# A change to a kernel

A Trainium2 kernel in Tile. Each change is traced through the code before it is run; then its result is given, and at the end why.

## The inputs

From the reference program:

~~~python
D_MODEL = 1024
BATCH = 1
SEQ = 512
DEPTH = 1
D_MIX = D_MODEL
D_SSM = D_MIX // 2
SSM_GROUP = 16
N_SSM_GROUPS = D_SSM // SSM_GROUP
SSM_STATE = 64
D_ATTN = D_MIX - D_SSM
HEAD_DIM = 64
N_HEADS = D_ATTN // HEAD_DIM
N_KV_HEADS = 2
KV_REP = N_HEADS // N_KV_HEADS
D_KV = N_KV_HEADS * HEAD_DIM
D_IN = D_SSM + D_ATTN + 2 * D_KV
WINDOW = 128
BLOCK = WINDOW
ROPE_THETA = 500000.0
ROPE_DIM = HEAD_DIM // 4
D_FF = ((8 * D_MODEL // 3 + 255) // 256) * 256
RES_HALF = 0.5
EPS = 1e-6
NEG_INF = -1e30
DT_MIN = 1e-3
DT_MAX = 1e-1
kernel_name = "hymba_s5_swa_sink_macaron"
F32 = jnp.float32
~~~

The reference program's inputs, by name, type and shape:

~~~text
x: float32 [1, 512, 1024]
ffn1_norm: float32 [1, 1024]
ffn1_w_gate: float32 [1, 1024, 2816]
ffn1_w_up: float32 [1, 1024, 2816]
ffn1_w_down: float32 [1, 2816, 1024]
mix_norm: float32 [1, 1024]
w_in: float32 [1, 1024, 1280]
ssm_A_re: float32 [1, 32, 64]
ssm_A_im: float32 [1, 32, 64]
ssm_log_dt: float32 [1, 32]
ssm_B_re: float32 [1, 32, 64, 16]
ssm_B_im: float32 [1, 32, 64, 16]
ssm_C_re: float32 [1, 32, 16, 64]
ssm_C_im: float32 [1, 32, 16, 64]
ssm_D: float32 [1, 512]
ssm_w_glu: float32 [1, 512, 512]
ssm_b_glu: float32 [1, 512]
attn_sinks: float32 [1, 8]
ssm_out_norm: float32 [1, 512]
attn_out_norm: float32 [1, 512]
w_out: float32 [1, 1024, 1024]
ffn2_norm: float32 [1, 1024]
ffn2_w_gate: float32 [1, 1024, 2816]
ffn2_w_up: float32 [1, 1024, 2816]
ffn2_w_down: float32 [1, 2816, 1024]
final_norm: float32 [1024]
~~~

## The kernel

This version passes the check below. Parts that the changes do not touch are left out, as marked.

~~~python
from contextlib import ExitStack
import numpy as np
import concourse.bacc as bacc
import concourse.bass as bass
import concourse.tile as tile
from concourse import mybir
from concourse.bass_utils import run_bass_kernel_spmd
F32 = mybir.dt.float32
F32R = mybir.dt.float32r
I32 = mybir.dt.int32
AF = mybir.ActivationFunctionType
ALU = mybir.AluOpType
AX = mybir.AxisListType
P = 128
D = 1024
L = 512
KT = D // P
DFF = 2816
NF = DFF // P
NG = 32
NP = NG // 2
SC = 16
T = 8
NCH = L // T
NH = 8
HD = 64
HALF = 8
EPS = 1e-6
FGROUPS = ((0, 6), (6, 12), (12, 17), (17, 22))
RND = 12582912.0
ORDER = "Y0 Q0 Q1 S0 Q2 Q3 E0 S1 Y1 T0 E1 Z0 V0 S2 T1 Z1 E2 V1 O0 S3 G0 T2 E3 O1 G1 V2 G2 T3 O2 V3 G3 O3"
PIO2 = [float.fromhex("0x1.92p+0"), float.fromhex("0x1.fb4p-12"), float.fromhex("0x1.4442d18469899p-24")]
def lay_out(inp):
    g = {n: np.asarray(a, dtype=a.dtype) for n, a in inp.items()}
    c = np.ascontiguousarray
    out = {}
    out["xT"] = c(g["x"].reshape(L, D).T.reshape(KT, P, L))
    def wtiles(w):
        k, m = w.shape
        return w.reshape(k // P, P, m // P, P).transpose(2, 1, 0, 3)
    for i in (1, 2):
        gt = wtiles(g[f"ffn{i}_w_gate"][0])
        up = wtiles(g[f"ffn{i}_w_up"][0])
        out[f"wgu{i}"] = c(np.stack([gt, up], axis=1))
        out[f"wd{i}"] = c(wtiles(g[f"ffn{i}_w_down"][0]))
    w_in = g["w_in"][0]
    out["wu"] = c(wtiles(w_in[:, :512]))
    wq = w_in[:, 512:1024].reshape(D, 2, 4, HD).transpose(0, 2, 1, 3).reshape(D, 512)
    out["wq"] = c(wq.reshape(4, 2, P, 512).transpose(0, 2, 1, 3))
    out["wkv"] = c(w_in[:, 1024:].reshape(2, 4, P, 256).transpose(0, 2, 1, 3))
    out["wglu"] = c(wtiles(g["ssm_w_glu"][0]).reshape(2, 2, P, 4, P).transpose(0, 2, 1, 3, 4).reshape(2, P, 8, P))
    wo = wtiles(g["w_out"][0]).reshape(4, 2, P, 2, 4, P)
    out["wout"] = c(wo.transpose(3, 0, 2, 1, 4, 5).reshape(2, 4, P, 8, P))
    def cols(v):
        return v.reshape(-1, P).T
    out["gains"] = c(np.concatenate(
        [cols(g["ffn1_norm"][0]), cols(g["mix_norm"][0]), cols(g["ffn2_norm"][0]), cols(g["final_norm"]),
         cols(g["ssm_out_norm"][0]), cols(g["attn_out_norm"][0]), cols(g["ssm_b_glu"][0]),
         np.tile(g["attn_sinks"][0][None, :], (P, 1))], axis=1))
    def dup(a):
        return np.tile(a.T, (2, 1))
    out["sprm"] = c(np.concatenate(
        [dup(g["ssm_A_re"][0]), dup(g["ssm_A_im"][0]), np.tile(g["ssm_log_dt"][0][None, :], (P, 1))], axis=1))
    def pairs(a):
        return a.reshape(NP, 2 * 64, SC).transpose(1, 0, 2).reshape(P, NP * SC)
    out["sB"] = c(np.concatenate([pairs(g["ssm_B_re"][0]), pairs(g["ssm_B_im"][0])], axis=1))
    cre = g["ssm_C_re"][0].transpose(2, 0, 1)
    cim = g["ssm_C_im"][0].transpose(2, 0, 1)
    out["sC"] = c(np.stack([np.concatenate([cre, cim]).reshape(P, 512),
                            np.concatenate([cim, cre]).reshape(P, 512)], axis=1))
    cbd = np.zeros((2, 2, 64, NP, 2, SC), np.float32)
    for g2 in range(2):
        cbd[0, g2, :, :, g2] = cre[:, g2::2]
        cbd[1, g2, :, :, g2] = cim[:, g2::2]
    out["sCbd"] = c(cbd.reshape(2, P, 512).transpose(1, 0, 2))
    dp = np.zeros((P, NG, SC), np.float32)
    dd = g["ssm_D"][0].reshape(NG, SC)
    for ch in range(SC):
        dp[112 + ch, :, ch] = dd[:, ch]
    out["sD"] = c(dp.reshape(P, 512))
    inv = np.float32(500000.0) ** (-np.arange(HALF, dtype=np.float32) * np.float32(2.0) / np.float32(16.0))
    ang = np.arange(L, dtype=np.float32)[:, None] * inv.astype(np.float32)[None, :]
    cs, sn = np.cos(ang.astype(np.float64)), np.sin(ang.astype(np.float64))
    tab = np.concatenate([cs, cs, -sn, sn], axis=1).astype(np.float32)
    tab = tab.reshape(4, P, 32).transpose(1, 0, 2).reshape(P, 128)
    q = np.arange(P)[:, None]
    s = np.arange(2 * P)[None, :]
    diff = q + P - s
    mask = np.where((diff >= 0) & (diff < P), 0.0, -1e30)
    sgn = np.where(np.arange(P) < 64, 1.0, -1.0)[:, None]
    out["cst"] = c(np.concatenate([np.eye(P), np.ones((P, P)), tab, mask, sgn], axis=1).astype(np.float32))
    return out
class Body:
    def __init__(self, ctx, tc, d, out):
        self.tc, self.nc, self.d, self.out = tc, tc.nc, d, out
        self.cp = ctx.enter_context(tc.tile_pool(name="cp", bufs=1))
        self.wp = ctx.enter_context(tc.tile_pool(name="wp", bufs=3))
        self.tp = ctx.enter_context(tc.tile_pool(name="tp", bufs=2))
        self.m2p = ctx.enter_context(tc.tile_pool(name="m2p", bufs=45))
        self.pp = ctx.enter_context(tc.tile_pool(name="pp", bufs=8, space=bass.MemoryType.PSUM))
        self.dp = ctx.enter_context(tc.tile_pool(name="dp", bufs=1, space=bass.MemoryType.DRAM))
    def m2(self, dt=F32, name="m2"):
        return self.m2p.tile([P, 512], dt, name=name, tag="m2")
    def ps(self, name="ps"):
        return self.pp.tile([P, 512], F32, name=name, tag="ps")
    def tiny(self, n, name, dt=F32):
        return self.tp.tile([P, n], dt, name=name)
    def weight(self, src, cols, shape=None):
        nc = self.nc
        raw = self.wp.tile([P, 1024], F32, name="wraw")[:, :cols]
        nc.sync.dma_start(raw, src)
        hi = self.wp.tile([P, 1024], F32R, name="whi")[:, :cols]
        nc.scalar.copy(hi, raw)
        lo = self.wp.tile([P, 1024], F32R, name="wlo")[:, :cols]
        nc.vector.tensor_tensor(lo, raw, hi.bitcast(F32), op=ALU.subtract)
        return hi, lo
    def mm3(self, out, wh, wl, xh, xl, start, stop):
        mm = self.nc.tensor.matmul
        mm(out, wh, xh, start=start, stop=False)
        mm(out, wh, xl, start=False, stop=False)
        mm(out, wl, xh, start=False, stop=stop)
    def split_gain(self, x, g):
        nc = self.nc
        hi = self.m2(F32R, "hi")
        nc.scalar.activation(hi, x, AF.Copy, scale=g)
        lo = self.m2(F32R, "lo")
        nc.vector.scalar_tensor_tensor(lo, x, g, hi.bitcast(F32), op0=ALU.mult, op1=ALU.subtract)
        return hi, lo
    def split(self, x):
        nc = self.nc
        hi = self.m2(F32R, "hi")
        nc.scalar.copy(hi, x)
        lo = self.m2(F32R, "lo")
        nc.vector.tensor_tensor(lo, x, hi.bitcast(F32), op=ALU.subtract)
        return hi, lo
    def rsqrt(self, v, n):
        nc = self.nc
        y = self.tiny(n, "rs_y")
        nc.vector.tensor_scalar(y.bitcast(I32), v.bitcast(I32), -0.5, 1597463007.0, op0=ALU.mult, op1=ALU.add)
        for _ in range(3):
            t = self.tiny(n, "rs_t")
            nc.vector.tensor_tensor(t, y, y, op=ALU.mult)
            u = self.tiny(n, "rs_u")
            nc.vector.scalar_tensor_tensor(u, t, -0.5, v, op0=ALU.mult, op1=ALU.mult)
            z = self.tiny(n, "rs_y")
            nc.vector.scalar_tensor_tensor(z, u, 1.5, y, op0=ALU.add, op1=ALU.mult)
            y = z
        return y
    def rstd_tok(self, pieces, dim):
        nc = self.nc
        pr = self.ps("pr")
        for tt in range(4):
            for i, s in enumerate(pieces):
                nc.tensor.matmul(pr[:, tt:tt + 1], s[:, tt * P:(tt + 1) * P], self.ones[:, 0:1],
                                 start=(i == 0), stop=(i == len(pieces) - 1))
        v = self.tiny(4, "rs_v")
        nc.vector.tensor_scalar(v, pr[:, 0:4], 1.0 / dim, EPS, op0=ALU.mult, op1=ALU.add)
        return self.rsqrt(v, 4)
    def rstd_bcast(self, rtok):
        nc = self.nc
        dg = self.m2(name="dg")
        nc.vector.tensor_tensor(dg.rearrange("p (t q) -> p t q", t=4),
                                self.ident.rearrange("p (o q) -> p o q", o=1).broadcast_to([P, 4, P]),
                                rtok.rearrange("p (t o) -> p t o", o=1).broadcast_to([P, 4, P]), op=ALU.mult)
        pr = self.ps("prb")
        nc.tensor.matmul(pr, self.ones, dg, start=True, stop=True)
        r = self.m2(name="R")
        nc.scalar.copy(r, pr)
        return r
    class SumSq:
        def __init__(self, b):
            self.b, self.acc, self.n = b, None, 0
            self.pieces = []
        def add(self, x, last=False):
            b = self.b
            sq = b.m2(name="sq")
            b.nc.scalar.activation(sq, x, AF.Square)
            if last:
                self.pieces = [self.acc, sq]
            elif self.acc is None:
                self.acc = sq
            else:
                b.nc.gpsimd.tensor_tensor(self.acc, self.acc, sq, op=ALU.add)
    def consts(self):
        nc = self.nc
        self.cst = self.cp.tile([P, 641], F32, name="cst")
        self.gains = self.cp.tile([P, 52], F32, name="gains")
        nc.scalar.dma_start(self.gains, self.d["gains"])
        self.ident = self.cst[:, 0:128]
        self.ones = self.cst[:, 128:256]
        self.rope = self.cst[:, 256:384].rearrange("p (t c) -> p t c", t=4)
        self.mask = self.cst[:, 384:640]
        self.sgn = self.cst[:, 640:641]
        gs = self.gains
        self.g_ffn1, self.g_mix, self.g_ffn2, self.g_fin = (gs[:, i * 8:i * 8 + 8] for i in range(4))
        self.g_ssm, self.g_attn, self.b_glu = (gs[:, 32 + i * 4:36 + i * 4] for i in range(3))
        self.sinks = gs[:, 44:52]
    def start(self):
        nc = self.nc
        self.x = []
        for k in range(KT):
            x = self.cp.tile([P, 512], F32, name=f"x{k}")
            nc.scalar.dma_start(x, self.d["xT"][k])
            self.x.append(x)
        nc.scalar.dma_start(self.cst, self.d["cst"])
    def prenorm(self, g):
        self.xg = []
        self.ss = self.SumSq(self)
        self.next_gain = g
    def prenorm_tile(self, m):
        g = self.next_gain
        if g is not None:
            self.xg.append(self.split_gain(self.x[m], g[:, m:m + 1]))
        self.ss.add(self.x[m], last=(m == KT - 1))
    def norm_tok(self):
        self.rtok = self.rstd_tok(self.ss.pieces, D)
    def norm_bcast(self):
        self.R = self.rstd_bcast(self.rtok)
    def ffn(self, i, next_gain, extra):
        nc = self.nc
        xg = self.xg
        wgu, wd = self.d[f"wgu{i}"], self.d[f"wd{i}"]
        def background():
            if extra:
                extra.pop(0)()
        for gi, (f0, f1) in enumerate(FGROUPS):
            acts = []
            for f in range(f0, f1):
                pair = []
                for gu in range(2):
                    wh, wl = self.weight(wgu[f, gu].rearrange("p k m -> p (k m)"), 1024)
                    ps = self.ps("gu")
                    for k in range(KT):
                        self.mm3(ps, wh[:, k * P:(k + 1) * P], wl[:, k * P:(k + 1) * P], xg[k][0], xg[k][1],
                                 k == 0, k == KT - 1)
                    pair.append(ps)
                    if f == 0:
                        (self.norm_bcast if gu else self.norm_tok)()
                    else:
                        background()
                R = self.R
                g = self.m2(name="g")
                nc.vector.tensor_tensor(g, pair[0], R, op=ALU.mult)
                s = self.m2(name="s")
                nc.scalar.activation(s, g, AF.Silu)
                u = self.m2(name="u")
                nc.vector.tensor_tensor(u, pair[1], R, op=ALU.mult)
                a = self.m2(name="a")
                nc.vector.tensor_tensor(a, s, u, op=ALU.mult)
                acts.append(self.split(a))
            last = gi == len(FGROUPS) - 1
            if last:
                self.prenorm(next_gain)
            nf = f1 - f0
            for m in range(KT):
                wh, wl = self.weight(wd[m, :, f0:f1].rearrange("p k m -> p (k m)"), nf * P)
                ps = self.ps("dn")
                for j in range(nf):
                    self.mm3(ps, wh[:, j * P:(j + 1) * P], wl[:, j * P:(j + 1) * P], acts[j][0], acts[j][1],
                             j == 0, j == nf - 1)
                nc.vector.scalar_tensor_tensor(self.x[m], ps, 0.5, self.x[m], op0=ALU.mult, op1=ALU.add)
                if last:
                    self.prenorm_tile(m)
                else:
                    background()
        while extra:
            extra.pop(0)()
    def prep_steps(self):
        nc, cp, tp, d = self.nc, self.cp, self.tp, self.d
        V, G = nc.vector, nc.gpsimd
        steps = []
        def step(f):
            steps.append(f)
            return f
        S = self
        def tt(out, a, b, op, eng=None):
            (eng or V).tensor_tensor(out, a, b, op=op)
        def ts(out, a, s1, op0, s2=None, op1=None):
            if s2 is None:
                V.tensor_scalar(out, a, s1, None, op0=op0)
            else:
                V.tensor_scalar(out, a, s1, s2, op0=op0, op1=op1)
        def stt(out, a, s, b, op0, op1):
            V.scalar_tensor_tensor(out, a, s, b, op0=op0, op1=op1)
        scr = {}
        def t32(name):
            if name not in scr:
                if scr.get("n", 16) == 16:
                    scr["tile"] = self.m2(name="scr")
                    scr["n"] = 0
                scr[name] = scr["tile"][:, scr["n"] * NG:(scr["n"] + 1) * NG]
                scr["n"] += 1
            return scr[name]
        def rint(out, a, scale):
            t = self.tiny(NG, "s_rint")
            ts(t, a, scale, ALU.mult, RND, ALU.add)
            ts(out, t, RND, ALU.subtract)
        def poly(out, r, cs, first):
            p = self.tiny(NG, "s_pl")
            ts(p, r, cs[0], ALU.mult)
            for cc in cs[1:]:
                q = self.tiny(NG, "s_pl")
                stt(q, p, cc, r, ALU.add, ALU.mult)
                p = q
            ts(out, p, first, ALU.add)
        def exp(out, x):
            xc = t32("xc")
# ... lines 308 to 326 left out
        prm = cp.tile([P, 3 * NG], F32, name="s_prm")
        are, aim, ldt = (prm[:, i * NG:(i + 1) * NG] for i in range(3))
        ar, ai, er, cs_, sn_, zr, zi = (cp.tile([P, NG], F32, name=f"s_{n}")
                                        for n in ("ar", "ai", "er", "c", "s", "zr", "zi"))
        @step
        def _():
            nc.sync.dma_start(prm, d["sprm"])
            dt = t32("dt")
            exp(dt, ldt)
            x = t32("x")
            tt(x, are, dt, ALU.mult)
            S.phi = t32("phi")
            tt(S.phi, aim, dt, ALU.mult)
            exp(er, x)
# ... lines 341 to 395 left out
        pr = {n: cp.tile([P, NP], F32, name=f"p_{n}") for n in ("ar", "ai", "er", "c", "s", "zr", "zi")}
        @step
        def _():
            for n, src in (("ar", ar), ("ai", ai), ("er", er), ("c", cs_), ("s", sn_), ("zr", zr), ("zi", zi)):
                v = src.rearrange("p (q g) -> p q g", g=2)
                for g2 in range(2):
                    V.tensor_copy(pr[n][g2 * 64:g2 * 64 + 64], v[g2 * 64:g2 * 64 + 64, :, g2])
        def big(name):
            return cp.tile([P, 4096], F32, name=name, tag="big", bufs=2)
        S.big = big
        aB = big("aB").rearrange("p (r q s c) -> p r q s c", r=2, q=NP, s=T)
        def bc(v, n):
            k = v.shape[1]
            return v.rearrange("p (q o) -> p q o", o=1).broadcast_to([P, k, n])
        def half(t, i):
            return t[:, i * 256:(i + 1) * 256].rearrange("p (q c) -> p q c", q=NP)
        @step
# ... lines 413 to 426 left out
            def f():
                arb, aib = bc(pr["ar"], SC), bc(pr["ai"], SC)
                x, y = aB[:, 0, :, s + 1], aB[:, 1, :, s + 1]
                t = S.m2(name="tB")
                t2 = S.m2(name="tB2")
                tt(half(t, 0), x, arb, ALU.mult, G)
                tt(half(t, 1), y, aib, ALU.mult, G)
                tt(aB[:, 0, :, s], half(t, 0), half(t, 1), ALU.subtract, G)
                tt(half(t2, 0), y, arb, ALU.mult, G)
                tt(half(t2, 1), x, aib, ALU.mult, G)
                tt(aB[:, 1, :, s], half(t2, 0), half(t2, 1), ALU.add, G)
# ... lines 438 to 442 left out
        def matv(r, q4):
            def f():
                ps = S.ps("tV")
                for i in range(4):
                    q = q4 * 4 + i
                    nc.tensor.transpose(ps[:, i * P:(i + 1) * P], aB[:, r, q].rearrange("p s c -> p (s c)"), S.ident)
                (nc.scalar.copy if q4 % 2 else V.tensor_copy)(S.matV[r][:, q4 * 512:(q4 + 1) * 512], ps)
            return f
# ... lines 451 to 453 left out
        dz = S.dp.tile([SC, NG, 15, SC], F32, name="dz")
# ... lines 455 to 478 left out
        def _():
            S.matC = big("matC").rearrange("p (g s c) -> p g s c", g=NG, s=T)
            pq = [S.m2(name="sC") for _ in range(2)]
            for i in range(2):
                nc.sync.dma_start(pq[i], d["sC"][:, i])
            x0, y0 = S.m2(name="X0"), S.m2(name="Y")
            ts(x0, pq[0], S.sgn, ALU.mult)
            ts(y0, pq[1], -1.0, ALU.mult)
            st["x"] = x0.rearrange("p (g c) -> p g c", c=SC)
            st["y"] = y0.rearrange("p (g c) -> p g c", c=SC)
# ... lines 489 to 508 left out
        S.rho = cp.tile([P, NP, NCH], F32, name="rho")
        S.ec = cp.tile([P, NP, NCH], F32, name="ec")
        S.es = cp.tile([P, NP, NCH], F32, name="es")
# ... lines 512 to 563 left out
    def load_matT(self):
        self.matT = self.big("matT").rearrange("p (g x) -> p g x", g=NG)
        zv = self.dz.rearrange("c g b e -> c g (b e)")
        for j in range(T):
            self.nc.sync.dma_start(self.matT[j * SC:(j + 1) * SC], zv[:, :, j * SC:(j + T) * SC])
    def mixing(self):
        nc, d = self.nc, self.d
        V, A, G, PE = nc.vector, nc.scalar, nc.gpsimd, nc.tensor
        xg = self.xg
        self.du = self.dp.tile([512, 512], F32, name="du")
# ... lines 574 to 592 left out
        rq = self.tiny(4, "rq")
        V.tensor_scalar(rq, rtok, 0.125, None, op0=ALU.mult)
        self.v = self.m2(name="v").rearrange("p (t c) -> p t c", t=4)
        self.kT = self.m2(name="kT")
        self.qT = [None] * 4
        pkv = [self.ps("pkv") for _ in range(4)]
        for c in range(2):
            wh, wl = self.weight(d["wkv"][c].rearrange("p k m -> p (k m)"), 1024)
            for kk in range(4):
                k = c * 4 + kk
                for t in range(4):
                    xs = [xg[k][i][:, t * P:(t + 1) * P] for i in range(2)]
                    wsl = slice(kk * 256, (kk + 1) * 256)
                    o = pkv[t][:, 0:256]
                    PE.matmul(o, xs[0], wh[:, wsl], start=(k == 0), stop=False)
                    PE.matmul(o, xs[0], wl[:, wsl], start=False, stop=False)
                    PE.matmul(o, xs[1], wh[:, wsl], start=False, stop=(k == KT - 1))
        ks = []
        for t in range(4):
            kt = self.tp.tile([P, 2, HD], F32, name="kt", bufs=4)
            A.activation(kt.rearrange("p h e -> p (h e)"), pkv[t][:, 0:P], AF.Copy, scale=rtok[:, t:t + 1])
            A.activation(self.v[:, t], pkv[t][:, P:2 * P], AF.Copy, scale=rtok[:, t:t + 1])
            self.apply_rope(kt, t, 2)
            ks.append(kt)
        self.ssm_state(0)
        pq = [self.ps("pq") for _ in range(4)]
        for c in range(4):
            wh, wl = self.weight(d["wq"][c].rearrange("p k m -> p (k m)"), 1024)
            for kk in range(2):
                k = c * 2 + kk
                for t in range(4):
                    xs = [xg[k][i][:, t * P:(t + 1) * P] for i in range(2)]
                    wsl = slice(kk * 512, (kk + 1) * 512)
                    PE.matmul(pq[t], xs[0], wh[:, wsl], start=(k == 0), stop=False)
                    PE.matmul(pq[t], xs[0], wl[:, wsl], start=False, stop=False)
                    PE.matmul(pq[t], xs[1], wh[:, wsl], start=False, stop=(k == KT - 1))
            if c == 0:
                self.ssm_state(1)
                self.load_matT()
            if c == 1:
                ps = self.ps("tk")
                for t in range(4):
                    PE.transpose(ps[:, t * P:(t + 1) * P], ks[t].rearrange("p h e -> p (h e)"), self.ident)
                A.copy(self.kT, ps)
        qs = []
        for t in range(4):
            q = self.m2(name="q").rearrange("p (h e) -> p h e", h=NH)
            A.activation(q.rearrange("p h e -> p (h e)"), pq[t], AF.Copy, scale=rq[:, t:t + 1])
            self.apply_rope(q, t, NH)
            qs.append(q)
        def tq(t):
            ps = self.ps("tq")
            for j in range(4):
                PE.transpose(ps[:, j * P:(j + 1) * P], qs[t][:, 2 * j:2 * j + 2].rearrange("p h e -> p (h e)"), self.ident)
            self.qT[t] = self.m2(name="qT").rearrange("p (j q) -> p j q", j=4)
            V.tensor_copy(self.qT[t].rearrange("p j q -> p (j q)"), ps)
        self.sc, self.probs = {}, {}
        self.attn = [(self.m2(F32R, "ah"), self.m2(F32R, "al")) for _ in range(4)]
        self.ss_ssm = self.SumSq(self)
        self.s2 = []
        self.y = [None] * 4
        self.ys = [None] * 4
        run = {"Q": tq, "S": self.scores, "E": self.softmax, "T": self.probs_t, "V": self.values, "O": self.attn_out,
               "Y": self.ssm_out, "Z": self.ssm_out_t, "G": self.glu}
        for step in ORDER.split():
            run[step[0]](int(step[1]))
        def half(w, m, src):
            ps = self.ps("ow")
            for k in range(4):
                c = ((m % 2) * 4 + k) * P
                self.mm3(ps, w[0][:, c:c + P], w[1][:, c:c + P], src[k][0], src[k][1], k == 0, k == 3)
            return ps
        self.prenorm(self.g_ffn2)
        for m in range(KT):
            if m % 2 == 0:
                w = self.weight(d["wout"][1, m // 2].rearrange("p k m -> p (k m)"), 1024)
            ps = half(w, m, self.attn)
            V.tensor_tensor(self.x[m], ps, self.x[m], op=ALU.add)
            if m == 2:
                rs = self.rstd_tok(self.ss_ssm.pieces, 512)
            if m == 5:
                Rs = self.rstd_bcast(rs)
        for m in range(KT):
            if m % 2 == 0:
                w = self.weight(d["wout"][0, m // 2].rearrange("p k m -> p (k m)"), 1024)
            ps = half(w, m, self.s2)
            t = self.m2(name="ot")
            V.tensor_tensor(t, ps, Rs, op=ALU.mult)
            V.tensor_tensor(self.x[m], t, self.x[m], op=ALU.add)
            self.prenorm_tile(m)
    def u_out(self, m, ps):
        u = self.m2(name="u")
        self.nc.vector.tensor_tensor(u.rearrange("p (s n) -> p s n", s=T), ps.rearrange("p (n s) -> p s n", s=T),
                                     self.R.rearrange("p (n s) -> p s n", s=T), op=ALU.mult)
        self.nc.sync.dma_start(self.du[m * P:(m + 1) * P], u)
    def u_load(self, h):
        duv = self.du.rearrange("(g c) (s n) -> s c g n", c=SC, s=T)
        U = self.cp.tile([P, 16, NCH], F32, name="U", tag="u4", bufs=2)
        for s in range(T):
            self.nc.sync.dma_start(U[s * SC:(s + 1) * SC], duv[s][:, h * 16:(h + 1) * 16])
        self.U[h] = U
    def apply_rope(self, t, tt, nh):
        V = self.nc.vector
        cc = self.rope[:, tt, 0:16].rearrange("p (o e) -> p o e", o=1).broadcast_to([P, nh, 16])
        sn = self.rope[:, tt, 16:32].rearrange("p (o e) -> p o e", o=1)
        a = self.tp.tile([P, nh, 16], F32, name="ra")
        b = self.tp.tile([P, nh, 16], F32, name="rb")
        V.tensor_tensor(a, t[:, :, 0:16], cc, op=ALU.mult)
        V.tensor_tensor(b[:, :, 0:8], t[:, :, 8:16], sn[:, :, 0:8].broadcast_to([P, nh, 8]), op=ALU.mult)
        V.tensor_tensor(b[:, :, 8:16], t[:, :, 0:8], sn[:, :, 8:16].broadcast_to([P, nh, 8]), op=ALU.mult)
        V.tensor_tensor(t[:, :, 0:16], a, b, op=ALU.add)
    def ssm_state(self, h):
        nc = self.nc
        V, G, PE = nc.vector, nc.gpsimd, nc.tensor
        U = self.U[h]
        pv = [self.ps("pv") for _ in range(2)]
        for r in range(2):
            for qq in range(8):
                q = h * 8 + qq
                for g2 in range(2):
                    PE.matmul(pv[r][g2 * 64:(g2 + 1) * 64, qq * 64:(qq + 1) * 64],
                              self.matV[r][:, q * P + g2 * 64:q * P + g2 * 64 + 64],
                              U[:, 2 * qq + g2], start=True, stop=True)
        ec, es, rho = (t[:, h * 8:(h + 1) * 8].rearrange("p q n -> p (q n)") for t in (self.ec, self.es, self.rho))
        t = [self.m2(name=f"ri{i}") for i in range(4)]
        V.tensor_tensor(t[0], pv[0], ec, op=ALU.mult)
        V.tensor_tensor(t[1], pv[1], es, op=ALU.mult)
        V.tensor_tensor(t[2], pv[1], ec, op=ALU.mult)
        V.tensor_tensor(t[3], pv[0], es, op=ALU.mult)
        zr, zi = self.m2(name="zr"), self.m2(name="zi")
        G.tensor_tensor(zr, t[0], t[1], op=ALU.add)
        G.tensor_tensor(zi, t[2], t[3], op=ALU.subtract)
        wr, wi = self.m2(name="wr"), self.m2(name="wi")
        V.tensor_tensor_scan(wr, rho, zr, 0.0, op0=ALU.mult, op1=ALU.add)
        V.tensor_tensor_scan(wi, rho, zi, 0.0, op0=ALU.mult, op1=ALU.add)
        t = [self.m2(name=f"ro{i}") for i in range(4)]
        V.tensor_tensor(t[0], wr, ec, op=ALU.mult)
        G.tensor_tensor(t[1], wi, es, op=ALU.mult)
        V.tensor_tensor(t[2], wr, es, op=ALU.mult)
        G.tensor_tensor(t[3], wi, ec, op=ALU.mult)
        tv = [a.rearrange("p (q n) -> p q n", q=8) for a in t]
        self.S[h] = []
        for i in range(2):
            st = self.m2(name="S").rearrange("p (g n) -> p g n", g=8)
            self.S[h].append(st)
            G.memset(st[:, :, 0:1], 0.0)
            sv = st.rearrange("p (q g) n -> p q g n", g=2)
            qs = slice(4 * i, 4 * i + 4)
            for g2 in range(2):
                ip = slice(g2 * 64, g2 * 64 + 64)
                V.tensor_tensor(sv[0:64, :, g2, 1:], tv[0][ip, qs, :-1], tv[1][ip, qs, :-1], op=ALU.subtract)
                V.tensor_tensor(sv[64:128, :, g2, 1:], tv[2][ip, qs, :-1], tv[3][ip, qs, :-1], op=ALU.add)
    def ssm_out(self, h):
        nc = self.nc
        A, V, PE = nc.scalar, nc.vector, nc.tensor
        U = self.U[h]
        yg = self.cp.tile([P, T, 8, SC], F32, name="yg", tag="u4", bufs=2)
        for i in range(2):
            ps = self.ps("py")
            for g4 in range(4):
                for m2 in range(2):
                    gg = m2 * 8 + i * 4 + g4
                    g = h * 16 + gg
                    o = ps[m2 * 64:(m2 + 1) * 64, g4 * P:(g4 + 1) * P]
                    PE.matmul(o, U[:, gg], self.matT[:, g], start=True, stop=False)
                    PE.matmul(o, self.S[h][m2][:, gg - m2 * 8], self.matC[:, g].rearrange("p s c -> p (s c)"),
                              start=False, stop=True)
            A.activation(yg[:, :, i * 4:(i + 1) * 4].rearrange("p s g c -> p g s c"),
                         ps.rearrange("p (g s c) -> p g s c", g=4, s=T), AF.Gelu_apprx_tanh)
        self.yg = getattr(self, "yg", {})
        self.yg[h] = yg
    def ssm_out_t(self, h):
        nc = self.nc
        A, V, PE = nc.scalar, nc.vector, nc.tensor
        yg = self.yg[h]
        for m2 in range(2):
            m = 2 * h + m2
            self.y[m], self.ys[m] = self.m2(name="y"), (self.m2(F32R, "yh"), self.m2(F32R, "yl"))
        for j in range(2):
            ps = self.ps("ty")
            for s4 in range(4):
                s = j * 4 + s4
                PE.transpose(ps[:, s4 * P:(s4 + 1) * P], yg[:, T - 1 - s].rearrange("p g c -> p (g c)"), self.ident)
            pv = ps.rearrange("p (s m n) -> p s m n", s=4, m=2)
            for m2 in range(2):
                m = 2 * h + m2
                y, hi, lo = (t[:, j * 256:(j + 1) * 256] for t in (self.y[m], *self.ys[m]))
                sv = lambda t: t.rearrange("p (s n) -> p s n", s=4)
                A.copy(sv(hi), pv[:, :, m2])
                V.tensor_copy(sv(y), pv[:, :, m2])
                V.tensor_tensor(lo, y, hi.bitcast(F32), op=ALU.subtract)
    def glu(self, m):
        nc = self.nc
        if m % 2 == 0:
            self.wg = self.weight(self.d["wglu"][m // 2].rearrange("p k m -> p (k m)"), 1024)
        ps = self.ps("glu")
        for k in range(4):
            c = ((m % 2) * 4 + k) * P
            self.mm3(ps, self.wg[0][:, c:c + P], self.wg[1][:, c:c + P], self.ys[k][0], self.ys[k][1], k == 0, k == 3)
        sg = self.m2(name="sg")
        nc.scalar.activation(sg, ps, AF.Sigmoid, bias=self.b_glu[:, m:m + 1])
        y2 = self.m2(name="y2")
        nc.vector.tensor_tensor(y2.rearrange("p (n s) -> p s n", s=T), self.y[m].rearrange("p (s n) -> p s n", s=T),
                                sg.rearrange("p (s n) -> p s n", s=T), op=ALU.mult)
        self.ss_ssm.add(y2, last=(m == 3))
        self.s2.append(self.split_gain(y2, self.g_ssm[:, m:m + 1]))
    def scores(self, b):
        nc = self.nc
        V, A, PE = nc.vector, nc.scalar, nc.tensor
        nk = 1 if b == 0 else 2
        k0 = max(b - 1, 0) * P
        W = nk * P
        mask = self.mask[:, 2 * P - W:]
        mx = self.tiny(NH, "mx")
        sc = []
        for hp in (0, 2, 1, 3):
            ps = self.ps("sc")
            for i in range(2):
                h = hp * 2 + i
                rows = slice((h // 4) * 64, (h // 4) * 64 + 64)
                PE.matmul(ps[:, i * 256:i * 256 + W], self.qT[b][rows, h % 4], self.kT[rows, k0:k0 + W],
                          start=True, stop=True)
            s = self.m2(name="s")
            for i in range(2):
                h = hp * 2 + i
                V.tensor_tensor_reduce(s[:, i * 256:i * 256 + W], ps[:, i * 256:i * 256 + W], mask, 1.0, -3.0e38,
                                       op0=ALU.add, op1=ALU.max, accum_out=mx[:, h:h + 1])
            sc.append((hp, s))
        m = self.tiny(NH, "m")
        V.tensor_tensor(m, mx, self.sinks, op=ALU.max)
        ng = self.tp.tile([P, NH], F32, name="ng", bufs=4)
        V.tensor_scalar(ng, m, -1.0, None, op0=ALU.mult)
        ds = self.tp.tile([P, NH], F32, name="ds", bufs=4)
        V.tensor_tensor(ds, self.sinks, m, op=ALU.subtract)
        self.sc[b] = (sc, ng, ds)
    def softmax(self, b):
        nc = self.nc
        V, A = nc.vector, nc.scalar
        W = P if b == 0 else 2 * P
        sc, ng, ds = self.sc[b]
        sums, es = self.tiny(NH, "sums"), self.tiny(NH, "es")
        prs = []
        for hp, s in sc:
            pr = self.m2(name="pr")
            for i in range(2):
                h = hp * 2 + i
                A.activation(pr[:, i * 256:i * 256 + W], s[:, i * 256:i * 256 + W], AF.Exp, bias=ng[:, h:h + 1],
                             accum_out=sums[:, h:h + 1])
            prs.append((hp, pr))
        A.activation(es, ds, AF.Exp)
        den = self.tiny(NH, "den")
        V.tensor_tensor(den, sums, es, op=ALU.add)
        rec = self.tp.tile([P, NH], F32, name="rec", bufs=4)
        V.reciprocal(rec, den)
        self.probs[b] = (prs, rec)
    def probs_t(self, b):
        nc = self.nc
        V, A, PE = nc.vector, nc.scalar, nc.tensor
        nk = 1 if b == 0 else 2
        W = nk * P
        prs, rec = self.probs[b]
        pts = {}
        for n, (hp, pr) in enumerate(prs):
            ps = self.ps("pt")
            for i in range(2):
                for kb in range(nk):
                    c = (i * nk + kb) * P
                    PE.transpose(ps[:, c:c + P], pr[:, i * 256 + kb * P:i * 256 + (kb + 1) * P], self.ident)
            pt = self.m2(name="pt")
            (A.copy if n % 2 else V.tensor_copy)(pt[:, :2 * W], ps[:, :2 * W])
            pts[hp] = pt
        self.probs[b] = (prs, rec, pts)
    def values(self, b):
        nc = self.nc
        V, A, PE = nc.vector, nc.scalar, nc.tensor
        nk = 1 if b == 0 else 2
        k0 = max(b - 1, 0)
        prs, rec, pts = self.probs[b]
        po = self.ps("po")
        for hp, _ in prs:
            for h in (2 * hp, 2 * hp + 1):
                kv = h // 4
                for kb in range(nk):
                    c = ((h % 2) * nk + kb) * P
                    PE.matmul(po[:, h * HD:(h + 1) * HD], pts[hp][:, c:c + P],
                              self.v[:, k0 + kb, kv * HD:(kv + 1) * HD], start=(kb == 0), stop=(kb == nk - 1))
        ya = self.m2(name="ya")
        V.tensor_tensor(ya.rearrange("p (h e) -> p h e", h=NH), po.rearrange("p (h e) -> p h e", h=NH),
                        rec.rearrange("p (h o) -> p h o", o=1).broadcast_to([P, NH, HD]), op=ALU.mult)
        sq, ssq = self.m2(name="sq"), self.tiny(1, "ssq")
        A.activation(sq, ya, AF.Square, accum_out=ssq)
        vv = self.tiny(1, "vv")
        V.tensor_scalar(vv, ssq, 1.0 / 512, EPS, op0=ALU.mult, op1=ALU.add)
        rr = self.rsqrt(vv, 1)
        yn = self.m2(name="yn")
        V.tensor_scalar(yn, ya, rr, None, op0=ALU.mult)
        self.probs[b] = yn
    def attn_out(self, b):
        nc = self.nc
        yn = self.probs[b]
        ps = self.ps("ty")
        for k in range(4):
            nc.tensor.transpose(ps[:, k * P:(k + 1) * P], yn[:, k * P:(k + 1) * P], self.ident)
        for k in range(4):
            g = self.g_attn[:, k:k + 1]
            hi, lo = (a[:, b * P:(b + 1) * P] for a in self.attn[k])
            nc.scalar.activation(hi, ps[:, k * P:(k + 1) * P], AF.Copy, scale=g)
            nc.vector.scalar_tensor_tensor(lo, ps[:, k * P:(k + 1) * P], g, hi.bitcast(F32),
                                           op0=ALU.mult, op1=ALU.subtract)
    def finish(self):
        nc = self.nc
        self.norm_tok()
        self.norm_bcast()
        for m in range(KT):
            o = self.m2(name="o")
            nc.vector.scalar_tensor_tensor(o, self.x[m], self.g_fin[:, m:m + 1], self.R, op0=ALU.mult, op1=ALU.mult)
            nc.sync.dma_start(self.out[m], o)
def kernel(**inputs):
    arrs = lay_out(inputs)
    nc = bacc.Bacc("TRN2", target_bir_lowering=False, num_devices=1)
    d = {n: nc.dram_tensor(n, a.shape, F32, kind="ExternalInput").ap() for n, a in arrs.items()}
    out = nc.dram_tensor("out", (KT, P, L), F32, kind="ExternalOutput").ap()
    with tile.TileContext(nc, schedule_with_timeline_sim=True) as tc, ExitStack() as ctx:
        b = Body(ctx, tc, d, out)
        b.consts()
        b.start()
        b.prenorm(b.g_ffn1)
        for m in range(KT):
            b.prenorm_tile(m)
        b.ffn(1, b.g_mix, b.prep_steps())
        b.mixing()
        b.ffn(2, None, [])
        b.finish()
    r = run_bass_kernel_spmd(nc, [arrs], core_ids=[0])
    o = r.results[0]["out"]
    return np.ascontiguousarray(o.reshape(D, L).T).reshape(1, L, D)
~~~

## The check

Each version is built for the chip and then run in the instruction-level simulator with its race detector on. The run must end, and the outputs must be finite and agree with the reference within bounds. A version can fail by a data race, a semaphore race, a deadlock, NaN or inf, wrong values, a read of memory that it has not written, or a refusal by the build. The simulator fills memory that was never written with NaN and refuses most reads of bytes that still belong to an earlier tile. Tile gives a tile its slot at its first write; tiles of one tag take their slots in the order in which the code first writes them, while other ready work may be reordered; a deadlock over slots is found when the kernel is built. The race detector takes semaphore waits and drains, with what follows from them, as order. Queue order serves between TensorE's matmuls and transposes, except in the row-tile case below; on another engine it does not order a compute instruction's write after an earlier compute instruction's read, whatever the distance. It also counts as data races, when nothing orders them, two engines on one PSUM bank and 32-partition quadrant, reads included; two matmuls from different row tiles of one tiling mode into one bank and quadrant; and two Pool instructions in which different Q7 cores both read or both write the same 16 partitions, the cores being counted from each operand's start partition. A wait on an engine's compute instruction covers its earlier compute instructions. Most reads of SBUF or PSUM bytes last written under another tensor's name are refused, padding included.

## Change 1, to the kernel above

~~~diff
--- before.py
+++ after.py
@@ -26,9 +26,10 @@
 HD = 64
 HALF = 8
 EPS = 1e-6
-FGROUPS = ((0, 6), (6, 12), (12, 17), (17, 22))
+FGROUPS = {1: ((0, 6), (6, 12), (12, 17), (17, 22)), 2: ((0, 6), (6, 12), (12, 18), (18, 22))}
 RND = 12582912.0
-ORDER = "Y0 Q0 Q1 S0 Q2 Q3 E0 S1 Y1 T0 E1 Z0 V0 S2 T1 Z1 E2 V1 O0 S3 G0 T2 E3 O1 G1 V2 G2 T3 O2 V3 G3 O3"
+ORDER = "Y0 Q0 Q1 S0 Q2 Q3 E0 S1 Y1 T0 E1 Z0 V0 S2 T1 Z1 E2 G0 V1 O0 S3 G1 T2 G2 E3 O1 G3 V2 N0 T3 O2 V3 N1 D0 D1 D2 D3 W0 W1 W2 W3 O3 " \
+        "X0 X1 X2 X3 W4 X4 W5 X5 W6 X6 W7 X7"
 PIO2 = [float.fromhex("0x1.92p+0"), float.fromhex("0x1.fb4p-12"), float.fromhex("0x1.4442d18469899p-24")]
 def lay_out(inp):
     g = {n: np.asarray(a, dtype=a.dtype) for n, a in inp.items()}
@@ -105,15 +106,19 @@
         return self.pp.tile([P, 512], F32, name=name, tag="ps")
     def tiny(self, n, name, dt=F32):
         return self.tp.tile([P, n], dt, name=name)
-    def weight(self, src, cols, shape=None):
-        nc = self.nc
-        raw = self.wp.tile([P, 1024], F32, name="wraw")[:, :cols]
-        nc.sync.dma_start(raw, src)
-        hi = self.wp.tile([P, 1024], F32R, name="whi")[:, :cols]
+    def weight_tiles(self):
+        return (self.wp.tile([P, 1024], F32, name="wraw"), self.wp.tile([P, 1024], F32R, name="whi"),
+                self.wp.tile([P, 1024], F32R, name="wlo"))
+    def weight_part(self, tiles, src, c0, c1):
+        nc = self.nc
+        raw, hi, lo = (t[:, c0:c1] for t in tiles)
+        nc.sync.dma_start(raw, src[:, c0:c1])
         nc.scalar.copy(hi, raw)
-        lo = self.wp.tile([P, 1024], F32R, name="wlo")[:, :cols]
         nc.vector.tensor_tensor(lo, raw, hi.bitcast(F32), op=ALU.subtract)
-        return hi, lo
+    def weight(self, src, cols):
+        t = self.weight_tiles()
+        self.weight_part(t, src, 0, cols)
+        return t[1][:, :cols], t[2][:, :cols]
     def mm3(self, out, wh, wl, xh, xl, start, stop):
         mm = self.nc.tensor.matmul
         mm(out, wh, xh, start=start, stop=False)
@@ -137,12 +142,12 @@
         nc = self.nc
         y = self.tiny(n, "rs_y")
         nc.vector.tensor_scalar(y.bitcast(I32), v.bitcast(I32), -0.5, 1597463007.0, op0=ALU.mult, op1=ALU.add)
-        for _ in range(3):
+        for i in range(3):
             t = self.tiny(n, "rs_t")
             nc.vector.tensor_tensor(t, y, y, op=ALU.mult)
             u = self.tiny(n, "rs_u")
             nc.vector.scalar_tensor_tensor(u, t, -0.5, v, op0=ALU.mult, op1=ALU.mult)
-            z = self.tiny(n, "rs_y")
+            z = self.tiny(n, "rs_y") if i < 2 else self.tp.tile([P, n], F32, name="rs_o", bufs=6)
             nc.vector.scalar_tensor_tensor(z, u, 1.5, y, op0=ALU.add, op1=ALU.mult)
             y = z
         return y
@@ -197,12 +202,22 @@
         self.sinks = gs[:, 44:52]
     def start(self):
         nc = self.nc
-        self.x = []
+        self.prenorm(self.g_ffn1)
+        self.x = [self.cp.tile([P, 512], F32, name=f"x{k}") for k in range(KT)]
+        src = self.d["wgu1"][0]
+        ws = []
         for k in range(KT):
-            x = self.cp.tile([P, 512], F32, name=f"x{k}")
-            nc.scalar.dma_start(x, self.d["xT"][k])
-            self.x.append(x)
-        nc.scalar.dma_start(self.cst, self.d["cst"])
+            if k in (0, 1, 4):
+                gu, c0, c1 = ((0, 0, 512), (0, 512, 1024), (1, 0, 1024))[(0, 1, 4).index(k)]
+                if c0 == 0:
+                    ws.append(self.weight_tiles())
+                self.weight_part(ws[gu], src[gu].rearrange("p k m -> p (k m)"), c0, c1)
+            nc.sync.dma_start(self.x[k], self.d["xT"][k])
+            self.xg.append(self.split_gain(self.x[k], self.g_ffn1[:, k:k + 1]))
+        for k in range(KT):
+            self.ss.add(self.x[k], last=(k == KT - 1))
+        nc.sync.dma_start(self.cst, self.d["cst"])
+        self.first = [(w[1], w[2]) for w in ws]
     def prenorm(self, g):
         self.xg = []
         self.ss = self.SumSq(self)
@@ -223,12 +238,16 @@
         def background():
             if extra:
                 extra.pop(0)()
-        for gi, (f0, f1) in enumerate(FGROUPS):
+        groups = FGROUPS[i]
+        for gi, (f0, f1) in enumerate(groups):
             acts = []
             for f in range(f0, f1):
                 pair = []
                 for gu in range(2):
-                    wh, wl = self.weight(wgu[f, gu].rearrange("p k m -> p (k m)"), 1024)
+                    if i == 1 and f == 0:
+                        wh, wl = self.first[gu]
+                    else:
+                        wh, wl = self.weight(wgu[f, gu].rearrange("p k m -> p (k m)"), 1024)
                     ps = self.ps("gu")
                     for k in range(KT):
                         self.mm3(ps, wh[:, k * P:(k + 1) * P], wl[:, k * P:(k + 1) * P], xg[k][0], xg[k][1],
@@ -248,8 +267,10 @@
                 a = self.m2(name="a")
                 nc.vector.tensor_tensor(a, s, u, op=ALU.mult)
                 acts.append(self.split(a))
-            last = gi == len(FGROUPS) - 1
+            last = gi == len(groups) - 1
             if last:
+                if i == 2:
+                    return self.tail(f0, acts)
                 self.prenorm(next_gain)
             nf = f1 - f0
             for m in range(KT):
@@ -649,37 +670,31 @@
         self.sc, self.probs = {}, {}
         self.attn = [(self.m2(F32R, "ah"), self.m2(F32R, "al")) for _ in range(4)]
         self.ss_ssm = self.SumSq(self)
-        self.s2 = []
+        self.s2, self.y2 = [None] * 4, []
         self.y = [None] * 4
         self.ys = [None] * 4
+        wt, po = {}, {}
+        def out_half(half, m):
+            key = (half, m // 2)
+            if key not in wt:
+                wt[key] = self.weight(d["wout"][half, m // 2].rearrange("p k m -> p (k m)"), 1024)
+            w = wt[key]
+            if half == 0:
+                po[m] = self.ps("ow")
+            for k in range(4):
+                c = ((m % 2) * 4 + k) * P
+                src = (self.s2, self.attn)[half][k]
+                self.mm3(po[m], w[0][:, c:c + P], w[1][:, c:c + P], src[0], src[1], half == 0 and k == 0,
+                         half == 1 and k == 3)
+            if half == 1:
+                V.tensor_tensor(self.x[m], po[m], self.x[m], op=ALU.add)
+                self.prenorm_tile(m)
+        self.prenorm(self.g_ffn2)
         run = {"Q": tq, "S": self.scores, "E": self.softmax, "T": self.probs_t, "V": self.values, "O": self.attn_out,
-               "Y": self.ssm_out, "Z": self.ssm_out_t, "G": self.glu}
+               "Y": self.ssm_out, "Z": self.ssm_out_t, "G": self.glu, "N": self.ssm_rstd, "D": self.ssm_norm,
+               "W": lambda m: out_half(0, m), "X": lambda m: out_half(1, m)}
         for step in ORDER.split():
             run[step[0]](int(step[1]))
-        def half(w, m, src):
-            ps = self.ps("ow")
-            for k in range(4):
-                c = ((m % 2) * 4 + k) * P
-                self.mm3(ps, w[0][:, c:c + P], w[1][:, c:c + P], src[k][0], src[k][1], k == 0, k == 3)
-            return ps
-        self.prenorm(self.g_ffn2)
-        for m in range(KT):
-            if m % 2 == 0:
-                w = self.weight(d["wout"][1, m // 2].rearrange("p k m -> p (k m)"), 1024)
-            ps = half(w, m, self.attn)
-            V.tensor_tensor(self.x[m], ps, self.x[m], op=ALU.add)
-            if m == 2:
-                rs = self.rstd_tok(self.ss_ssm.pieces, 512)
-            if m == 5:
-                Rs = self.rstd_bcast(rs)
-        for m in range(KT):
-            if m % 2 == 0:
-                w = self.weight(d["wout"][0, m // 2].rearrange("p k m -> p (k m)"), 1024)
-            ps = half(w, m, self.s2)
-            t = self.m2(name="ot")
-            V.tensor_tensor(t, ps, Rs, op=ALU.mult)
-            V.tensor_tensor(self.x[m], t, self.x[m], op=ALU.add)
-            self.prenorm_tile(m)
     def u_out(self, m, ps):
         u = self.m2(name="u")
         self.nc.vector.tensor_tensor(u.rearrange("p (s n) -> p s n", s=T), ps.rearrange("p (n s) -> p s n", s=T),
@@ -795,7 +810,17 @@
         nc.vector.tensor_tensor(y2.rearrange("p (n s) -> p s n", s=T), self.y[m].rearrange("p (s n) -> p s n", s=T),
                                 sg.rearrange("p (s n) -> p s n", s=T), op=ALU.mult)
         self.ss_ssm.add(y2, last=(m == 3))
-        self.s2.append(self.split_gain(y2, self.g_ssm[:, m:m + 1]))
+        self.y2.append(y2)
+    def ssm_rstd(self, i):
+        if i == 0:
+            self.rs = self.rstd_tok(self.ss_ssm.pieces, 512)
+        else:
+            self.Rs = self.rstd_bcast(self.rs)
+    def ssm_norm(self, m):
+        V = self.nc.vector
+        yn = self.m2(name="yn")
+        V.scalar_tensor_tensor(yn, self.y2[m], self.g_ssm[:, m:m + 1], self.Rs, op0=ALU.mult, op1=ALU.mult)
+        self.s2[m] = self.split(yn)
     def scores(self, b):
         nc = self.nc
         V, A, PE = nc.vector, nc.scalar, nc.tensor
@@ -899,14 +924,60 @@
             nc.scalar.activation(hi, ps[:, k * P:(k + 1) * P], AF.Copy, scale=g)
             nc.vector.scalar_tensor_tensor(lo, ps[:, k * P:(k + 1) * P], g, hi.bitcast(F32),
                                            op0=ALU.mult, op1=ALU.subtract)
-    def finish(self):
-        nc = self.nc
-        self.norm_tok()
-        self.norm_bcast()
-        for m in range(KT):
-            o = self.m2(name="o")
-            nc.vector.scalar_tensor_tensor(o, self.x[m], self.g_fin[:, m:m + 1], self.R, op0=ALU.mult, op1=ALU.mult)
-            nc.sync.dma_start(self.out[m], o)
+    def tail(self, f0, acts):
+        nc = self.nc
+        nf = NF - f0
+        wd = self.d["wd2"]
+        hi = self.cp.tile([P, 4096], F32R, name="tailhi", tag="big", bufs=2)
+        lo = self.cp.tile([P, 4096], F32R, name="taillo", tag="big", bufs=2)
+        for q in range(4):
+            raw = self.wp.tile([P, 1024], F32, name="wraw")
+            nc.sync.dma_start(raw.rearrange("p (a c) -> p a c", a=2),
+                              wd[2 * q:2 * q + 2, :, f0:].rearrange("a p k m -> p a (k m)"))
+            c = slice(q * 1024, (q + 1) * 1024)
+            nc.scalar.copy(hi[:, c], raw)
+            nc.vector.tensor_tensor(lo[:, c], raw, hi[:, c].bitcast(F32), op=ALU.subtract)
+        for h in range(2):
+            t = slice(h * 256, (h + 1) * 256)
+            acc = None
+            for m in range(KT):
+                ps = self.ps("dn")[:, 0:256]
+                for j in range(nf):
+                    c = slice((m * nf + j) * P, (m * nf + j + 1) * P)
+                    self.mm3(ps, hi[:, c], lo[:, c], acts[j][0][:, t], acts[j][1][:, t], j == 0, j == nf - 1)
+                x = self.x[m][:, t]
+                nc.vector.scalar_tensor_tensor(x, ps, 0.5, x, op0=ALU.mult, op1=ALU.add)
+                sq = self.m2(name="sq")[:, 0:256]
+                nc.scalar.activation(sq, x, AF.Square)
+                if m == 0:
+                    acc = sq
+                elif m < KT - 1:
+                    nc.gpsimd.tensor_tensor(acc, acc, sq, op=ALU.add)
+            pr = self.ps("pr")
+            for tt in range(2):
+                for n, s in enumerate((acc, sq)):
+                    nc.tensor.matmul(pr[:, tt:tt + 1], s[:, tt * P:(tt + 1) * P], self.ones[:, 0:1],
+                                     start=(n == 0), stop=(n == 1))
+            v = self.tiny(2, "rs_v2")
+            nc.vector.tensor_scalar(v, pr[:, 0:2], 1.0 / D, EPS, op0=ALU.mult, op1=ALU.add)
+            r = self.rsqrt(v, 2)
+            dg = self.m2(name="dg")[:, 0:256]
+            for tt in range(2):
+                nc.vector.tensor_scalar(dg[:, tt * P:(tt + 1) * P], self.ident, r[:, tt:tt + 1], None, op0=ALU.mult)
+            prb = self.ps("prb")[:, 0:256]
+            nc.tensor.matmul(prb, self.ones, dg, start=True, stop=True)
+            R = self.m2(name="R")[:, 0:256]
+            nc.scalar.copy(R, prb)
+            for m in range(KT):
+                o = self.m2(name="o")[:, 0:256]
+                x, g = self.x[m][:, t], self.g_fin[:, m:m + 1]
+                if m % 3 == 2:
+                    xg = self.m2(name="xg")[:, 0:256]
+                    nc.scalar.activation(xg, x, AF.Copy, scale=g)
+                    nc.gpsimd.tensor_tensor(o, xg, R, op=ALU.mult)
+                else:
+                    nc.vector.scalar_tensor_tensor(o, x, g, prb, op0=ALU.mult, op1=ALU.mult)
+                (nc.scalar if m % 2 else nc.sync).dma_start(self.out[m][:, t], o)
 def kernel(**inputs):
     arrs = lay_out(inputs)
     nc = bacc.Bacc("TRN2", target_bir_lowering=False, num_devices=1)
@@ -916,13 +987,9 @@
         b = Body(ctx, tc, d, out)
         b.consts()
         b.start()
-        b.prenorm(b.g_ffn1)
-        for m in range(KT):
-            b.prenorm_tile(m)
         b.ffn(1, b.g_mix, b.prep_steps())
         b.mixing()
         b.ffn(2, None, [])
-        b.finish()
     r = run_bass_kernel_spmd(nc, [arrs], core_ids=[0])
     o = r.results[0]["out"]
     return np.ascontiguousarray(o.reshape(D, L).T).reshape(1, L, D)
~~~

### Trace

1. The hunks, in diff order.
   - `FGROUPS` becomes a dict keyed by ffn number. `ORDER` is re-sequenced with N, D, W, X.
   - `weight` is split into `weight_tiles` and `weight_part` (tags wraw, whi, wlo, 3 bufs).
   - `rsqrt`: the last result moves to tag `rs_o`, 6 bufs.
   - `start`: loads on sync, interleaved with the first weights. Builds `xg`, `ss` and `self.first`.
   - `ffn`: takes `self.first` for i=1, f=0, and leaves through `tail` for i=2.
   - `mixing`: `out_half` accumulates both halves in one PSUM tile `po[m]`.
   - `glu` stores y2. `ssm_rstd` and `ssm_norm` are new.
   - `finish` is replaced by `tail` (tag big, m2, ps, `rs_v2`). `kernel` drops the old calls.

2. `start`, by hand. At k=0 the tuple gives (0,0,512): `weight_tiles()` is appended as ws[0] and `weight_part` loads columns 0..511. At k=1 it gives (0,512,1024): c0 is not 0, so ws[0] is reused. At k=4 it gives (1,0,1024): ws[1] is appended and written whole. Is any column of `self.first` unwritten? No: gate gets 512+512 and up gets 1024. `src[gu]` is [128,8,128], so "p (k m)" is 1024 wide. The wp tags hold two tiles of three.

3. Are `xg` and `ss` ready for ffn 1? `self.prenorm(self.g_ffn1)` sets them empty before the loop, and eight `split_gain` results are appended in k order. The gains DMA stands in `consts`, before `start`. SumSq keeps sq0, adds 1..6 on Pool, and at k=7 sets `pieces = [acc, sq]`. `cst` is loaded after the x tiles, while `self.ones` is first read in `norm_tok`, which is traced later, so Tile records that dependency.

4. `weight` with cols below 1024. For wd the source is 6·128=768, 5·128=640 or 512 wide. `src[:, 0:cols]` and the returned `t[1][:, :cols]` match what was written, and matmuls read j*P up to nf*P. Nothing past the written columns is read.

5. `rsqrt`. For i=0 and 1, z is `rs_y`; for i=2 it is `rs_o`. With two `rs_y` slots, y0 and z0 are live together, then z0 and z1, so no third is wanted. `rs_o` holders are the token rstd values, `rs` from N0 to N1, and rr of V0..V3, each short. At most three live against six slots. Widths 4, 2 and 1 share a tag sized to the largest. Growth with `rs_v2` is a few hundred bytes at most; the full SBUF sum cannot be formed, since allocations lie in omitted lines.

6. `ORDER` dependencies. Z0 and Z1 precede G0, so all four `ys` exist. G0, G1 use the first wglu weight; G2, G3 the second, allocated after G1. V0 before O0, V1 before O1, T2 before V2, V2 before O2, T3 before V3, V3 before O3. G3 precedes N0, N0 precedes N1, N1 precedes D0..D3, and those precede W0. Every X comes after O3, so `self.attn` has all four b columns. No early name is read.

7. m2 slots (45), counted in code order. Before Y0: S 4, v, kT, q 4 = 10. After Y0: 8. After S0: 11. After E0, Q2 and Q3: 11. After S1: 14, after Y1: 12, after T0 and E1: 12. Z0 adds y 2 and ys 4: 18. V0: -4 +1 = 15. S2: 18. Z1: 24. G0 leaves acc and y2 and frees y[0]: 25. V1: 22. O0 writes attn 8 and frees yn: 29. S3: about 31. G1, G2: 31. G3 frees ys. D0..D3 write s2 8 and free y2 4. In the X phase: attn 8, s2 8, next xg rising to 16, acc and sq: about 34. Temporaries of one step add at most four or five. Does any point need a 46th? None does, so no slot cycle arises.

8. PSUM in the out-projection. W0..W3 hold four banks; O3 takes a fifth. X0..X3 finish po[0..3] and their `V.tensor_tensor(self.x[m], po[m], ...)` releases them; W4 takes one more, X4 frees it, and so on. The peak is below eight. Accumulation: half 0, k=0 carries start, nothing later in the tile does, and the last matmul of half 1 carries stop. Other tiles' starts hit other banks; per the Trainium skill's PSUM page `first_mm` clears only the bank containing its output, so the open sum keeps its bits.

9. Weights in that phase. Keys (0,0), (0,1), (1,0), (1,1), (0,2) at W4, (1,2) at X4, then W5 and X5 reuse both. Two are live of three slots. `(self.s2, self.attn)[half]` pairs with wout[0] for s2 and wout[1] for attn, as the removed code paired them.

10. Does the normalization keep its value? The old form was (y2·g)@W·Rs, with Rs varying by token, the free axis. The new `yn` is y2·g·Rs and the contraction runs over partitions, so the factor commutes. y2 is written in natural "p (n s)" order, like Rs. `split(yn)` gives F32R operands.

11. `self.prenorm(self.g_ffn2)` now runs before the steps. It rebinds `self.xg` and `self.ss`; `mixing` holds its own `xg`, the token norm was already taken, and steps use `self.ss_ssm`. The X steps run m=0..7 ascending, so xg is ordered and `last` falls on 7.

12. `tail` weights. Groups for i=2 end at (18,22), so nf=4. raw is viewed [128,2,512] and the source is [128,2,4·128]. q writes columns q·1024 onward: tile m sits at m·512, matching (m*nf+j)*P. The last index is (7·4+3)·128 = 3968, ending at 4096. Both big slots are wanted: printed late users are matC and matT, last read in Y1, before ffn 2. matV's allocation is left out, but its last printed read is `ssm_state(1)`. Slots are obtainable.

13. `tail` arithmetic. h=0 takes columns 0..255. m=0 sets acc; m=1..6 add on Pool; m=7 leaves sq. The pr matmuls read two 128-column blocks, all written. Column tt=1 opens with start after column 0 is finished; clearing touches bits, not data. v [P,2] feeds dg per block, whose 256 columns are both written before the ones matmul. h=1 repeats on 256..511, disjoint.

14. Operands and engines. Does Pool touch PSUM? `gpsimd.tensor_tensor(o, xg, R)` has only SBUF tiles. The vector STT has one PSUM tensor, prb, beside x. `nc.scalar.copy(R, prb)` and the vector reads share a bank × quadrant, which the PSUM page says collides even read against read. Tile tracks a tensor's accesses by bank and puts a wait between the two engines. Its only ACT reader is that copy; the m%3==2 activations read x in SBUF.

15. Outputs: m odd on scalar, even on sync, each writing `self.out[m][:, t]` from its own o tile. Two h values cover 512 columns, eight m cover all rows. The early return skips `while extra`, with an empty list.

16. Weighing. No certain fault and no reachable possible one was found. The riskiest new access is the shared read of `prb` by ScalarE and VectorE, closed because `nc.scalar.copy(R, prb)` precedes the vector reads of one Tile tensor and same-bank pairs are serialized. The next is the open group in `po[m]`, closed by `half == 0 and k == 0`. Left-over risk lies in SBUF space through omitted lines. The forecast is that the version passes.

Verdict before the run: it passes the check (chance of passing: 88 in 100).

### Result

The version passed the check.

## Why change 1 passed

A near version deadlocked:

~~~text
DeadlockException: Deadlock detected!
Tile whi_4938 (needed by I-4941, InstTensorCopy from kernel.py::116) is waiting for a slot of tag 'whi' (without tag= or offset=, a tile's tag is its name) of pool 'wp' (bufs=3); all of that tag's slots are held by whi_4816, whi_4848, whi_4893.
Tile wraw_5061 (needed by I-5064, InstDMACopy from kernel.py::115) is waiting for a slot of tag 'wraw' (without tag= or offset=, a tile's tag is its name) of pool 'wp' (bufs=3); all of that tag's slots are held by wraw_4937, wraw_4983, wraw_5002.
[cut]
~~~

From that version to this one:

~~~diff
--- before.py
+++ after.py
@@ -143,10 +143,10 @@
         y = self.tiny(n, "rs_y")
         nc.vector.tensor_scalar(y.bitcast(I32), v.bitcast(I32), -0.5, 1597463007.0, op0=ALU.mult, op1=ALU.add)
-        for _ in range(3):
+        for i in range(3):
             t = self.tiny(n, "rs_t")
             nc.vector.tensor_tensor(t, y, y, op=ALU.mult)
             u = self.tiny(n, "rs_u")
             nc.vector.scalar_tensor_tensor(u, t, -0.5, v, op0=ALU.mult, op1=ALU.mult)
-            z = self.tiny(n, "rs_y")
+            z = self.tiny(n, "rs_y") if i < 2 else self.tp.tile([P, n], F32, name="rs_o", bufs=6)
             nc.vector.scalar_tensor_tensor(z, u, 1.5, y, op0=ALU.add, op1=ALU.mult)
             y = z
~~~

The easiest place to break was the `rs_y` tag, two slots from `tp`. `self.rs` is written at N0 and read at N1 by the multiply that fills `dg`. `ORDER` puts "T3 O2 V3" between them, and `values(3)` calls `rsqrt` again.

With the last result still under `rs_y`, `self.rs` holds one slot. V3's `y` takes the other, and its first `z` needs a third tile while `y` is still to be read. The slot of `self.rs` frees only after `dg`. But `dg` is an `m2` tile, and V3's `yn`, also `m2` and dependent on that `rsqrt`, must be first written before it. That closes a cycle. The rule comes from the check's text: tiles of one tag are first written in code order, and slot deadlocks are found at build.

The line that prevents it is `self.tp.tile([P, n], F32, name="rs_o", bufs=6)`: only the loop's own `y` and `z` need `rs_y`. The one-hunk diff ties the near failure to it. The message prints only `whi` and `wraw` waits before the cut; these are likely downstream, as output-projection weights stay held while `s2` waits for `self.Rs`. In the starting kernel no `rsqrt` stood between `rs = self.rstd_tok(...)` at `m == 2` and `rstd_bcast(rs)` at `m == 5`.

The trace in hindsight. The forecast was right. Step 5 touched the deciding line, but only partly closed the risk: it counted `rs_y` inside one `rsqrt` call and listed `rs` "from N0 to N1", without saying that V3's `rsqrt` falls in that span or that two `rs_y` slots would lock.

Its words "each short" are false for `rs`, which lives across T3, O2 and V3. Step 16 did not rank this risk at all. Step 4 is also wrong in one width: no `wd` source of 512 columns goes through `weight`, because the only group of four, (18, 22) of ffn 2, leaves through `tail`, which loads its own weights; the step's conclusion still holds for 768 and 640.

The slot counts in steps 7, 8 and 9 recount correctly. Step 7 takes counts from functions marked partly left out, step 12 leaves matV's allocation to unseen lines, and step 5 could form no full space total. The pass settles those doubts for the build and simulator: space, `m2` slots and `big` slots sufficed. It leaves the chip run unsettled (not run).

To carry over. When a reordering puts another call of a helper between a result's write and its last read, count that result as holding a slot of the helper's tag, and check whether its releasing reader must first write a tile of a tag in which a tile dependent on the second call's output must be first written before it.
